# A change to a kernel

A Trainium2 kernel in raw Bass for eight cores. Each change is traced through the code before it is run; then its result is given, and at the end why.

## The inputs

From the reference program:

~~~python
D_MODEL = 1024
BATCH = 16
SEQ = 2048
DEPTH = 2
N_META = 16
HEAD_DIM = 64
N_Q_HEADS = D_MODEL // HEAD_DIM
N_KV_HEADS = N_Q_HEADS // 4
GQA_GROUP = N_Q_HEADS // N_KV_HEADS
WINDOW = 128
BLOCK = 128
POOL_WINDOWS = (2, 4, 8, 16)
N_POOL_GROUPS = len(POOL_WINDOWS)
POOL_GROUP_DIM = D_MODEL // N_POOL_GROUPS
D_FF = ((8 * D_MODEL // 3 + 255) // 256) * 256
N_MIXERS = 2
N_ATTN_LAYERS = (DEPTH + 1) // N_MIXERS
N_POOL_LAYERS = DEPTH // N_MIXERS
QKV_DIM = (N_Q_HEADS + 2 * N_KV_HEADS) * HEAD_DIM
RMS_EPS = 1e-6
NEG_INF = -1e30
kernel_name = 'hybrid_window_gqa_multiscale_pool_macaron'
def setup_inputs(seed: int = 0) -> dict:
    key = jax.random.key(seed)
    ks = jax.random.split(key, 16)
    nrm = jax.random.normal
    f32 = jnp.float32
    return {
        'x': nrm(ks[0], (BATCH, SEQ, D_MODEL), f32),
        'meta_tokens': nrm(ks[1], (N_META, D_MODEL), f32),
        'ffn_norm': 1.0 + 0.02 * nrm(ks[2], (DEPTH, 2, D_MODEL), f32),
        'w_gate_up': nrm(ks[3], (DEPTH, 2, D_MODEL, 2 * D_FF), f32) * D_MODEL ** -0.5,
        'w_down': nrm(ks[4], (DEPTH, 2, D_FF, D_MODEL), f32) * D_FF ** -0.5,
        'mixer_norm': 1.0 + 0.02 * nrm(ks[5], (DEPTH, D_MODEL), f32),
        'w_qkv': nrm(ks[6], (N_ATTN_LAYERS, D_MODEL, QKV_DIM), f32) * D_MODEL ** -0.5,
        'q_norm': 1.0 + 0.02 * nrm(ks[7], (N_ATTN_LAYERS, HEAD_DIM), f32),
        'k_norm': 1.0 + 0.02 * nrm(ks[8], (N_ATTN_LAYERS, HEAD_DIM), f32),
        'sink_logit': nrm(ks[9], (N_ATTN_LAYERS, N_Q_HEADS), f32),
        'w_o': nrm(ks[10], (N_ATTN_LAYERS, N_Q_HEADS * HEAD_DIM, D_MODEL), f32) * (N_Q_HEADS * HEAD_DIM) ** -0.5,
        'w_pool_in': nrm(ks[11], (N_POOL_LAYERS, D_MODEL, D_MODEL), f32) * D_MODEL ** -0.5,
        'w_pool_group': nrm(ks[12], (N_POOL_LAYERS, N_POOL_GROUPS, POOL_GROUP_DIM, POOL_GROUP_DIM), f32) * POOL_GROUP_DIM ** -0.5,
        'pool_scale': 1.0 + 0.02 * nrm(ks[13], (N_POOL_LAYERS, D_MODEL), f32),
        'w_pool_out': nrm(ks[14], (N_POOL_LAYERS, D_MODEL, D_MODEL), f32) * D_MODEL ** -0.5,
    }
~~~

## The kernel

This version passes the check below. Parts that the changes do not touch are left out, as marked.

~~~python
import numpy as np
from contextlib import ExitStack
import concourse.bass as bass
import concourse.mybir as mybir
from concourse.bass_utils import run_bass_kernel_spmd
F32 = mybir.dt.float32
BF16 = mybir.dt.bfloat16
AF = mybir.ActivationFunctionType
ALU = mybir.AluOpType
AX = mybir.AxisListType
D = 1024
SEQ = 2048
NM = 16
L = SEQ + NM
KC = 8
NJ = 22
EPS = 1e-6
# ... lines 18 to 21 left out
    def __init__(self, name, lo=None, hi=None, grp=None, excl=False):
# ... lines 23 to 28 left out
        self.lo = lo
        self.hi = hi
        self.ov = []
class Op:
    __slots__ = ("idx", "eng", "thr", "fn", "dur", "deps", "sem", "inc", "nbytes", "val", "end", "done", "tag")
    def __init__(self, idx, eng, thr, fn, dur, deps, sem, inc, nbytes):
        self.idx = idx
        self.eng = eng
        self.thr = thr
        self.fn = fn
        self.dur = dur
        self.deps = deps
        self.sem = sem
        self.inc = inc
        self.nbytes = nbytes
# ... lines 44 to 52 stand in the diff
        self.tag = ""
        self.bufs = []
        self.semkeys = []
    def buf(self, name, lo=None, size=None, grp=None, excl=False):
        b = Buf(name, lo, None if lo is None else lo + size, grp, excl)
        if lo is not None:
            for o in self.bufs:
                if o.lo < b.hi and b.lo < o.hi and (grp is None or o.grp != grp):
                    o.ov.append(b)
                    b.ov.append(o)
            self.bufs.append(b)
        return b
    def _add(self, eng, thr, fn, dur, reads, writes, sem, inc, nbytes, also):
# ... lines 66 to 83 left out
        op = Op(idx, eng, thr, fn, dur, deps, sem, inc, nbytes)
# ... lines 85 to 95 left out
    def op(self, eng, thr, fn, dur, reads=(), writes=(), also=False):
        return self._add(eng, thr, fn, dur, reads, writes, eng, 1, 0, also)
    def dma(self, eng, thr, semkey, items, nbytes, reads=(), writes=()):
        if semkey not in self.semkeys:
            self.semkeys.append(semkey)
        dur = (0.6 if eng == "pool" else 0.06) * len(items)
        return self._add(eng, thr, items, dur, reads, writes, semkey, 16 * len(items), nbytes, False)
# ... lines 103 to 167 left out
    def emit(self, order, block, semobj, last):
        ops = self.ops
        def run(e, h):
            known = {}
            for o in order[e]:
# ... lines 173 to 183 left out
                if o.nbytes:
                    for dst, src in o.fn:
                        h.dma_start(out=dst, in_=src).then_inc(semobj[o.sem], 16)
# ... lines 187 to 194 left out
        def _(h):
            run("pe", h)
        @block.scalar
        def _(h):
            run("act", h)
        @block.vector
        def _(h):
            run("dve", h)
        @block.gpsimd
        def _(h):
# ... lines 205 to 207 left out
def t_dve(n):
    return 0.16 + n / 960.0
def t_act(n):
    return 0.2 + n / 1200.0
KS = 4
JS = [(0, 4), (4, 8), (8, 12), (12, 17), (17, 22)]
U0 = [(0, 400), (400, 384), (784, 256)]
U1 = [(1040, 512), (1552, 512)]
# ... lines 216 to 224 stand in the diff
        return nc.dram_tensor(name, list(shape), F32, kind="ExternalInput").ap()
    xT = din("xT", [2, 128, KC, L])
    wgu = din("wgu", [4, 128, NJ, 2048])
    wd = din("wd", [4, 128, KC, NJ * 128])
    cst_d = din("cst", [128, 208])
# ... lines 230 to 234 left out
    wq_d = din("wq", [128, KC, D])
# ... lines 236 to 244 left out
    R = Rec()
    with ExitStack() as st:
        ent = st.enter_context
        TOT = 220928
        sb = ent(nc.sbuf_tensor("sb", [128, TOT // 4], F32))
        ps = ent(nc.psum_tensor("ps", [128, 8, 512], F32))
        def carve(off, nbytes, dt=F32):
            a = sb[:, off // 4:(off + nbytes) // 4]
            return a.bitcast(BF16) if dt == BF16 else a
# ... lines 254 to 256 left out
            def take(self, nbytes, dt=F32):
                off = self.at
                self.at += (nbytes + 31) // 32 * 32
                assert self.at <= TOT, (self.at, TOT)
                return off, carve(off, nbytes, dt)
        ar = Area(0)
        _, CST = ar.take(832)
        _, IDF = ar.take(512)
        _, IDB = ar.take(256, BF16)
        _, ONE = ar.take(256, BF16)
        gains = CST[:, 0:48].rearrange("p (g k) -> p g k", k=KC)
# ... lines 268 to 273 left out
        nhalf = CST[:, 139:140]
        invc = CST[:, 140:204].rearrange("p (g e) -> p g e", e=16)
        Bc = R.buf("cst")
        BPS = [R.buf("ps%d" % i, excl=True) for i in range(8)]
        XNo, XN = ar.take(KC * 1040 * 2, BF16)
        ACo, AC = ar.take(NJ * 1040 * 2, BF16)
        NW = 5
# ... lines 281 to 297 stand in the diff
        rot = {}
        def nxt(key, n):
            v = rot.get(key, 0)
            rot[key] = (v + 1) % n
            return v
        HB = {}
        def h_new(stage, s, t0, t1):
# ... lines 305 to 307 left out
        def h_bufs(stage, s, t0, t1, m=None):
            if stage < 0:
                return []
            out = []
            got = 0
            for a, b, bufs in HB[(stage, s)]:
                if a < t1 and t0 < b:
                    got += min(b, t1) - max(a, t0)
                    out += bufs if m is None else [bufs[m]]
            assert got == t1 - t0, (stage, s, t0, t1, got)
            return out
        def h_ap(stage, s, t0, t1):
# ... lines 320 to 339 stand in the diff
            blk = [(min(i * m, n - m), m) for i in range(nb)]
            i = nxt("rr", 2)
            ra, bra = RA[i]
            rb, brb = RB[i]
            def mm(h):
                for j, (a, w) in enumerate(blk):
                    for k in range(kc):
                        ins = h.matmul(ps[:w, bk, 508 + j:509 + j], lhsT=Sv[:, k, a:a + w], rhs=ONE[:, 0:1], start=(k == 0), stop=(k == kc - 1))
                return ins
            R.op("pe", thr, mm, 0.09 * nb * kc, reads=[bsq, Bc], writes=[BPS[bk]])
            R.op("dve", thr, lambda h: h.tensor_scalar(out=ra[:m, 0:nb], in0=ps[:m, bk, 508:508 + nb], scalar1=1.0 / D, scalar2=EPS, op0=ALU.mult, op1=ALU.add),
                 0.2, reads=[BPS[bk]], writes=[bra])
            R.op("pool", thr, lambda h: h.tensor_tensor(out=rb[:m, 0:nb], in0=ra[:m, 0:nb], in1=nhalf[:m, :].to_broadcast([m, nb]), op=ALU.pow),
                 0.6 + 0.15 * nb, reads=[bra, Bc], writes=[brb])
            def mt(h):
                for j, (a, w) in enumerate(blk):
# ... lines 356 to 361 stand in the diff
            nt = sum(n for _, n in tiles)
            subs = subtiles(tiles)
            XV = XN[:, 0:KC * nt].rearrange("p (k t) -> p k t", k=KC)
            AV = AC[:, 0:NJ * nt].rearrange("p (j t) -> p j t", j=NJ)
            kx = ("x", nt)
            if kx not in XNB:
                XNB[kx] = [R.buf("xn", XNo, KC * 1040 * 2, "xn%d" % nt) for _ in subs]
                ACB[kx] = [[R.buf("ac", ACo + 2 * (j * nt + a - t0), 2 * n, "ac%d" % nt) for a, n in tiles] for j in range(NJ)]
# ... lines 370 to 391 stand in the diff
                w = nxt("w", NW)
                Wv = Wt[w][1][:, 0:2048].rearrange("p (g k c) -> p g k c", g=2, k=KC)
                R.dma("pool", "W", "w%d" % w, [(Wt[w][1][:, 0:2048], wgu[f, :, j, :])], 128 * 2048 * 4, reads=[H1[1][1]] if first and j == 1 else [H1[4][1]] if first and j == 2 else [], writes=[BW[w]])
                for ti, (a, n) in enumerate(tiles):
                    pg = nxt("gu", 2)
                    for g in range(2):
                        for k0 in range(0, KC, KS):
                            def mm(h, g=g, pg=pg, a=a, n=n, Wv=Wv, k0=k0):
                                for k in range(k0, k0 + KS):
                                    ins = h.matmul(ps[:, 2 * pg + g, :n], lhsT=Wv[:, g, k, :], rhs=XV[:, k, a - t0:a - t0 + n], start=(k == 0), stop=(k == KC - 1))
                                return ins
                            R.op("pe", "F", mm, t_pe(*[n] * KS), reads=[BW[w]] + xbufs(a, n), writes=[BPS[2 * pg + g]])
                    t = nxt("t", NT)
                    T = Tt[t][1]
                    R.op("act", "F", lambda h, pg=pg, n=n, T=T: h.activation(out=T[:, :n], in_=ps[:, 2 * pg, :n], func=AF.Tanh, scale=0.5),
                         t_act(n), reads=[BPS[2 * pg]], writes=[BT[t]])
                    R.op("dve", "F", lambda h, pg=pg, n=n, T=T: h.scalar_tensor_tensor(out=T[:, :n], in0=T[:, :n], scalar=1.0, in1=ps[:, 2 * pg, :n], op0=ALU.add, op1=ALU.mult),
                         t_dve(n), reads=[BT[t], BPS[2 * pg]], writes=[BT[t]])
                    R.op("dve", "F", lambda h, pg=pg, n=n, T=T, j=j, a=a: h.tensor_tensor(out=AV[:, j, a - t0:a - t0 + n], in0=T[:, :n], in1=ps[:, 2 * pg + 1, :n], op=ALU.mult),
                         t_dve(n), reads=[BT[t], BPS[2 * pg + 1]], writes=[ACB[kx][j][ti]])
            hb = h_new(dst, s, t0, t0 + nt)
            for m in range(KC):
# ... lines 414 to 420 stand in the diff
                    bk = nxt("dn", 3)
                    for j0, j1 in JS:
                        def mm(h, j0=j0, j1=j1, bk=bk, a=a, n=n, Wv=Wv):
                            for j in range(j0, j1):
                                ins = h.matmul(ps[:, bk, :n], lhsT=Wv[:, j, :], rhs=AV[:, j, a - t0:a - t0 + n], start=(j == 0), stop=(j == NJ - 1))
                            return ins
                        R.op("pe", "F", mm, t_pe(*[n] * (j1 - j0)), reads=[BW[w]] + [ACB[kx][j][ti] for j in range(j0, j1)], writes=[BPS[bk]])
                    R.op("dve", "F", lambda h, bk=bk, a=a, n=n, Rv=Rv: h.scalar_tensor_tensor(
# ... lines 429 to 437 stand in the diff
            return a, R.buf(name, off, nbytes)
        Ko, Kt = am.take(2 * L * 2, BF16)
        Kt = Kt.rearrange("p (r t) -> p r t", r=2)
        Vo, Vt = am.take(17 * 512, BF16)
        Vt = Vt.rearrange("p (b r x d) -> p b r x d", b=17, r=2, x=2)
# ... lines 443 to 445 left out
        QKV0 = am.at
        BK = [R.buf("K%d" % b, Ko, 4 * L, "K") for b in range(17)]
        BV = [R.buf("V%d" % b, Vo, 17 * 512, "V") for b in range(17)]
        aq = Area(QKV0)
        WQ, BWQ = mtake(aq, "wq", 16384, BF16)
        WQ = WQ.rearrange("p (k c) -> p k c", k=KC)
        WKV, BWKV = mtake(aq, "wkv", 8192, BF16)
# ... lines 453 to 460 stand in the diff
        KN = [mtake(aq, "kn%d" % i, 1024) for i in range(2)]
        QS = [mtake(aq, "qs%d" % i, 2048, BF16) for i in range(2)]
        CX = [mtake(aq, "cx%d" % i, 128) for i in range(2)]
        CY = [mtake(aq, "cy%d" % i, 128) for i in range(2)]
        at = Area(QKV0)
        WO, BWO = mtake(at, "wo", 16384, BF16)
        WO = WO.rearrange("p (k c) -> p k c", k=KC)
# ... lines 468 to 470 left out
        BMM, Bbmm = mtake(at, "bmm", 64)
        NB0, Bnb0 = mtake(at, "nb0", 64)
        QT = [mtake(at, "qt%d" % i, 2048, BF16) for i in range(2)]
        TM = [mtake(at, "tm%d" % i, 6144) for i in range(2)]
        TMM, BTMM = mtake(at, "tmm", 2048)
        PT = [mtake(at, "pt%d" % i, 3072, BF16) for i in range(4)]
        PM = [mtake(at, "pm%d" % i, 1024, BF16) for i in range(2)]
# ... lines 478 to 489 stand in the diff
                R.op("dve", "M", lambda h: h.memset(Vm, 0.0), 0.3, writes=[BVm])
            blocks = [(0, 16)] + [(16 + 128 * i, 128) for i in range(16)]
            def qkv(b):
                ks, nk = blocks[b]
                i = b % 2
                hq, bhq = HQ[i]
                Hb = hq[:, 0:KC * nk].rearrange("p (k t) -> p k t", k=KC)
# ... lines 497 to 518 stand in the diff
                            ins = h.matmul(ps[:nk, bk, :], lhsT=xv[:, k, :], rhs=W_[:, k, c0:c0 + 512], start=(k == 0), stop=(k == KC - 1))
                        return ins
                    R.op("pe", "M", mm, t_pe(*[512] * 8), reads=[bxq, bw], writes=[BPS[bk]])
                    R.op("act", "M", lambda h, bk=bk, r0=r0: h.activation(out=raw[:nk, r0:r0 + 512], in_=ps[:nk, bk, :], func=AF.Copy),
                         t_act(512), reads=[BPS[bk]], writes=[braw], also=bk < 6)
                yield
# ... lines 525 to 534 stand in the diff
                kn, bkn = KN[i]
                qn, bqn = QN[i]
# ... lines 537 to 544 stand in the diff
                qs, bqs = QS[i]
                qv = qs[:, 0:8 * nk]
                def mk(h):
                    for r in range(2):
                        ins = h.transpose(ps[:, 6, 128 * r:128 * r + nk], kn[:nk, 128 * r:128 * r + 128], IDF[:nk, :nk])
                    return ins
                R.op("pe", "M", mk, 0.6, reads=[bkn, Bc], writes=[BPS[6]])
                tb = ps[:, 7, :].bitcast(BF16)
                def mq(h):
                    for c in range(8):
                        ins = h.transpose(tb[:, 128 * c:128 * c + nk], qn[:nk, 128 * c:128 * c + 128], IDB[:nk, :nk])
# ... lines 556 to 563 left out
                if b == 0:
                    for r in range(2):
                        for x in range(2):
                            lo = 64 * x
# ... lines 568 to 629 left out
                    def mm(h, bks=bks, kks=kks, nk=nk):
                        for x in range(2):
                            ins = h.matmul(ps[:nk, bks[x], :W], lhsT=Kt[64 * x:64 * x + 64, p, kks:kks + nk], rhs=qv[64 * x:64 * x + 64, p * W:p * W + W], start=True, stop=True)
                        return ins
# ... lines 634 to 662 left out
                    def mm(h, r=r, kb=kb, last=last):
                        for bk in (6, 7):
                            for x in range(2):
                                kv = 2 * p + x
                                if r == 0:
                                    w = (Vm if bk == 6 else ONE[:, 0:64])[32 * kv:32 * kv + 32, :]
                                    ins = h.matmul(ps[64 * x:64 * x + 64, bk, :W], lhsT=w, rhs=pm[32 * kv:32 * kv + 32, :W], start=True, stop=False,
                                                   tile_position=(32 * kv, 64 * x))
                                else:
                                    nk = blocks[kb][1]
                                    w = Vt[:nk, kb, p, x, :] if bk == 6 else ONE[:nk, 0:64]
                                    pt = PT[o["pt"][x]][0]
                                    ins = h.matmul(ps[64 * x:64 * x + 64, bk, :W], lhsT=w, rhs=pt[:nk, (r - 1) * 512:(r - 1) * 512 + W], start=False, stop=last,
                                                   tile_position=(0, 64 * x))
                        return ins
# ... lines 678 to 691 left out
            def fin(o, ri):
                b, nq, p = o["b"], o["nq"], o["p"]
                W = 4 * nq
                rd, brd = RD[ri]
                g0 = 0 if b == 0 else (b - 1) // 2 * 256 + 16
                ng = 16 if b == 0 else 256
# ... lines 698 to 701 left out
                R.op("dve", "M", lambda h: h.tensor_tensor(
                    out=ov[:, 4 * p:4 * p + 4, a0:a0 + nq], in0=od[:, :W].rearrange("p (g a) -> p g a", g=4), in1=rd[:, :W].rearrange("p (g a) -> p g a", g=4), op=ALU.mult),
                    t_dve(W), reads=[bod, brd], writes=[BOT], also=not first_o)
                if p == 1 and b % 2 == 0:
                    oproj(g0, ng, ov)
# ... lines 707 to 713 stand in the diff
                    def mm(h, m=m, bk=bk):
                        for c in range(8):
                            ins = h.matmul(ps[:, bk, :ng], lhsT=WO[:, c, 128 * m:128 * m + 128], rhs=ov[:, c, :], start=(c == 0), stop=(c == 7))
                        return ins
# ... lines 718 to 724 stand in the diff
            for qb, p in work:
                cur = scores(qb, p, prev)
                if fins is not None:
                    fin(*fins)
                fins = None
# ... lines 730 to 737 left out
        ap_ = Area(MIX)
        WI, BWI = mtake(ap_, "wi", 16384, BF16)
        WI = WI.rearrange("p (k c) -> p k c", k=KC)
        WP, BWP = mtake(ap_, "wp", 16384, BF16)
        WP = WP.rearrange("p (k c) -> p k c", k=KC)
# ... lines 743 to 755 stand in the diff
        WT, BWT = mtake(aw, "wt", 16384, BF16)
        WT = WT.rearrange("p (k c) -> p k c", k=KC)
        WG, BWG = mtake(aw, "wg", 4096, BF16)
        WG = WG.rearrange("p (k c) -> p k c", k=KC)
        SC, BSC = mtake(aw, "sc", 4096)
        def poolmix(s):
            src, dst = 3, 4
# ... lines 763 to 767 left out
            for m in range(KC):
                for gg in range(2):
                    bk = 4 + nxt("p", 4)
                    def mm(h, m=m, gg=gg, bk=bk):
                        for g2 in range(2):
                            g = 2 * gg + g2
                            for kk in range(2):
                                ins = h.matmul(ps[:, bk, 256 * g2:256 * g2 + 256], lhsT=WT[:, 2 * g + kk, 128 * m:128 * m + 128], rhs=WG[:, 2 * g + kk, :],
                                               start=(kk == 0), stop=(kk == 1))
                        return ins
# ... lines 778 to 799 stand in the diff
                        t_dve(n), reads=[BHP, BPS[bk], Bc], writes=[BXP], also=k > 0)
                for ch in range(KC):
                    g = ch // 2
                    hw = 1 << g
                    ui = ch % 2
                    U, bu = UU[ui]
                    bk = 4 + nxt("p", 4)
                    def mm(h, ch=ch, bk=bk, n=n, Xv=Xv):
                        for k in range(KC):
                            ins = h.matmul(ps[:, bk, :n], lhsT=WI[:, k, 128 * ch:128 * ch + 128], rhs=Xv[:, k, :], start=(k == 0), stop=(k == KC - 1))
                        return ins
# ... lines 811 to 818 left out
                    cur, bcur = U, bu
# ... lines 820 to 822 left out
                    while w_ <= hw:
                        T, bt = TT[lv % 2]
                        ln -= w_
                        R.op("dve", "M", lambda h, cur=cur, T=T, w_=w_, ln=ln: h.tensor_tensor(out=T[:, 0:ln], in0=cur[:, 0:ln], in1=cur[:, w_:w_ + ln], op=ALU.add),
                             t_dve(ln), reads=[bcur], writes=[bt])
                        cur, bcur = T, bt
                        w_ *= 2
# ... lines 830 to 836 stand in the diff
                        R.op("dve", "M", lambda h, U=U, ch=ch, hw=hw, Pv=Pv: h.tensor_tensor(out=Pv[:, ch, 0:hw], in0=PS_[:, 0:hw], in1=U[:, 8:8 + hw], op=ALU.subtract),
                             0.15, reads=[BPSM, bu], writes=[BPL[ch]])
                    if o1 == L and hw > 1:
                        nr = hw - 1
                        tb = no - nr
                        R.op("dve", "M", lambda h, cur=cur, g=g, hw=hw, nr=nr, tb=tb: h.tensor_tensor(out=PS_[:, 0:nr], in0=cur[:, 8 + tb - hw:8 + tb - hw + nr], in1=invc[:, g, 8:8 + nr], op=ALU.mult),
# ... lines 843 to 846 left out
                for m in range(KC):
                    ri = nxt("pr", 6)
                    rv, brv = PR[ri]
                    R.dma("sp", "ML", "pr%d" % ri, [(rv[:, 0:no], h_ap(src, s, o0, o1)[:, m, :])], 128 * no * 4, reads=h_bufs(src, s, o0, o1, m), writes=[brv])
                    bk = 4 + nxt("p", 4)
                    def mm(h, m=m, bk=bk, no=no, Pv=Pv):
                        for c in range(8):
                            ins = h.matmul(ps[:, bk, :no], lhsT=WP[:, c, 128 * m:128 * m + 128], rhs=Pv[:, c, :], start=(c == 0), stop=(c == 7))
                        return ins
# ... lines 856 to 862 stand in the diff
            for tiles in ((U0L if f == 3 else U0), U1):
                ffn_unit(s, f, tiles, src, dst)
        ffn(0, 0)
        ffn(1, 0)
# ... lines 867 to 880 left out
        sems = {k: ent(nc.semaphore("s_" + k)) for k in ["pe", "act", "dve", "pool", "sp"]}
# ... lines 882 to 967 left out
    for core in range(8):
# ... lines 969 to 977 left out
    res = run_bass_kernel_spmd(nc, in_maps, core_ids=list(range(8)))
    out = np.empty((16, SEQ, D), f)
    for core in range(8):
# ... lines 981 to 983 left out
~~~

## The check

Each version is built for the chip and then run in the instruction-level simulator with its race detector on. The run must end, and the outputs must be finite and agree with the reference within bounds. A version can fail by a data race, a semaphore race, a deadlock, NaN or inf, wrong values, a read of memory that it has not written, or a refusal by the build. The simulator fills memory that was never written with NaN and refuses most reads of bytes that still belong to an earlier tile. The race detector takes semaphore waits and drains, with what follows from them, as order. Queue order serves between TensorE's matmuls and transposes, except in the row-tile case below; on another engine it does not order a compute instruction's write after an earlier compute instruction's read, whatever the distance. It also counts as data races, when nothing orders them, two engines on one PSUM bank and 32-partition quadrant, reads included; two matmuls from different row tiles of one tiling mode into one bank and quadrant; and two Pool instructions in which different Q7 cores both read or both write the same 16 partitions, the cores being counted from each operand's start partition. A wait on an engine's compute instruction covers its earlier compute instructions. Most reads of SBUF or PSUM bytes last written under another tensor's name are refused, padding included.

## Change 1, to the kernel above

~~~diff
--- before.py
+++ after.py
@@ -44,9 +44,9 @@
         self.val = None
         self.end = None
         self.done = False
-PRIO = {"C": 0, "MW": 1, "MQ": 1, "ML": 1, "MS": 2, "M": 3, "N": 4, "NL": 5, "R": 6, "S": 7, "W": 8, "F": 9}
+PRIO = {"C": 0, "Q": 5, "MW": 1, "MQ": 1, "MT": 4, "ML": 1, "MS": 2, "M": 3, "N": 4, "NL": 5, "R": 6, "S": 7, "W": 8, "F": 9}
 SEMLAT = 0.15
-LEAD = {("dve", "F"): 0.3, ("act", "F"): 0.3}
+LEAD = {}
 class Rec:
     def __init__(self):
         self.ops = []
@@ -216,9 +216,11 @@
 U0L = [(16, 512), (528, 512)]
 def subtiles(tiles):
     t0 = tiles[0][0]
-    n = sum(x for _, x in tiles)
-    s = 208 if n == 1040 else 256
-    return [(t0 + i, s) for i in range(0, n, s)]
+    if t0 == 0:
+        return [(0, 144), (144, 256), (400, 256), (656, 256), (912, 128)]
+    return [(t0 + i, 256) for i in range(0, 1024, 256)]
+def blocks_of(t0, t1):
+    return [(b, a, n) for b, a, n in [(0, 0, 16)] + [(i + 1, 16 + 128 * i, 128) for i in range(16)] if t0 <= a < t1]
 def build_program(ffns=4):
     nc = bass.Bass("TRN2", target_bir_lowering=False, dynamic_dma_scratch_size=8192)
     def din(name, shape):
@@ -281,17 +283,26 @@
         Wt = [ar.take(5632, BF16) for _ in range(NW)]
         NR = 3
         Rt = [ar.take(4160) for _ in range(NR)]
-        HNs = [(ar.take(8192)[1], R.buf("hn")) for _ in range(2)]
+        HN = (ar.take(8192)[1], R.buf("hn"))
         NT = 2
         Tt = [ar.take(2048) for _ in range(NT)]
-        SQo, SQ = ar.take(4096, BF16)
-        _, SA = ar.take(2048)
+        SQo, SQ = ar.take(4160, BF16)
+        FA = (ar.take(4160)[1], R.buf("fa"))
+        FS = [(ar.take(2080, BF16)[1], R.buf("fs")) for _ in range(2)]
+        MC, RC, BRC = {}, {}, {}
+        for k in range(5):
+            for s_ in range(2):
+                x = ar.take(136)[1]
+                MC[(k, s_)], RC[(k, s_)] = x[:, 0:17], x[:, 17:34]
+                BRC[(k, s_)] = [R.buf("rc") for _ in range(17)]
         RA = [(ar.take(32)[1], R.buf("ra")) for _ in range(2)]
         RB = [(ar.take(32)[1], R.buf("rb")) for _ in range(2)]
         BW = [R.buf("w%d" % i) for i in range(NW)]
         BR = [R.buf("r%d" % i) for i in range(NR)]
+        Rt.append((SQo, carve(SQo, 4160)))
+        BR.append(R.buf("r3", SQo, 4160))
         BT = [R.buf("t%d" % i) for i in range(NT)]
-        BSQ, BSA = R.buf("sq"), R.buf("sa")
+        BSQ = R.buf("sq", SQo, 4160)
         XNB = {}
         ACB = {}
         MIX = ar.at
@@ -320,20 +331,62 @@
             return xT[s, :, :, t0:t1] if stage < 0 else hd[stage][s][:, :, t0:t1]
         H1 = [(carve(MIX + 12288 * i, 8192), R.buf("h1_%d" % i, MIX + 12288 * i, 8192)) for i in range(5)]
         S1 = [(carve(MIX + 12288 * i + 8192, 4096, BF16), R.buf("s1_%d" % i, MIX + 12288 * i + 8192, 4096)) for i in range(5)]
-        H1[0] = HNs[1]
+        H1[0] = HN
         for i in range(5):
-            Hv = H1[i][0][:, 0:KC * 208].rearrange("p (k t) -> p k t", k=KC)
-            R.dma("sp", "C", "h1_%d" % i, [(Hv, xT[0, :, :, 208 * i:208 * i + 208])], 128 * KC * 208 * 4, writes=[H1[i][1]])
+            a, n = subtiles(U0)[i]
+            Hv = H1[i][0][:, 0:KC * n].rearrange("p (k t) -> p k t", k=KC)
+            R.dma("sp", "C", "h1_%d" % i, [(Hv, xT[0, :, :, a:a + n])], 128 * KC * n * 4, writes=[H1[i][1]])
             if i == 0:
                 R.dma("sp", "C", "cst", [(CST, cst_d), (IDF, idn_d)], 150000, writes=[Bc])
         R.op("dve", "C", lambda h: h.memset(ONE, 1.0), 0.2, writes=[Bc], also=True)
         R.op("act", "C", lambda h: h.activation(out=SQ[:, 0:8], in_=ONE[:, 0:8], func=AF.Tanh), 1.5, reads=[Bc], writes=[BSQ])
         R.op("dve", "C", lambda h: h.tensor_copy(out=IDB, in_=IDF), 0.2, reads=[Bc], writes=[Bc])
-        def add_chunks(Sv, n, thr, bsq, sa, bsa):
-            av = sa[:, 0:2 * n].rearrange("p (k t) -> p k t", k=2)
-            for o, x, y, rd, wr, m in ((av, Sv[:, 0:2, :], Sv[:, 2:4, :], [bsq], bsa, 2 * n), (av, av, Sv[:, 4:6, :], [bsq, bsa], bsa, 2 * n),
-                                       (av, av, Sv[:, 6:8, :], [bsq, bsa], bsa, 2 * n), (Sv[:, 0, :], av[:, 0, :], av[:, 1, :], [bsa], bsq, n)):
-                R.op("pool", thr, lambda h, o=o, x=x, y=y: h.tensor_tensor(out=o, in0=x, in1=y, op=ALU.add), 0.3 + m * 0.0019, reads=rd, writes=[wr])
+        def stats(key, t0, t1, acc, bacc, bk, thr):
+            bl = blocks_of(t0, t1)
+            mc, rc, brc = MC[key], RC[key], [BRC[key][b] for b, _, _ in bl]
+            def mm(h):
+                for i, (b, a, n) in enumerate(bl):
+                    ins = h.matmul(ps[:n, bk, 500 + i:501 + i], lhsT=acc[:, a - t0:a - t0 + n], rhs=ONE[:, 0:1], start=True, stop=True)
+                return ins
+            R.op("pe", thr, mm, 0.07 * len(bl) + 0.1, reads=[bacc, Bc], writes=[BPS[bk]])
+            for i0, i1 in ([(0, 1)] if bl[0][2] == 16 else []) + [(sum(x[2] == 16 for x in bl), len(bl))]:
+                if i0 < i1:
+                    n, b = bl[i0][2], bl[i0][0]
+                    R.op("dve", thr, lambda h, i0=i0, i1=i1, n=n, b=b: h.tensor_scalar(
+                        out=mc[:n, b:b + i1 - i0], in0=ps[:n, bk, 500 + i0:500 + i1], scalar1=1.0 / D, scalar2=EPS, op0=ALU.mult, op1=ALU.add),
+                        0.2, reads=[BPS[bk]], writes=brc[i0:i1])
+                    R.op("pool", thr, lambda h, i0=i0, i1=i1, n=n, b=b: h.tensor_tensor(
+                        out=rc[:n, b:b + i1 - i0], in0=mc[:n, b:b + i1 - i0], in1=nhalf[:n, :].to_broadcast([n, i1 - i0]), op=ALU.pow),
+                        0.6 + 0.17 * (i1 - i0), reads=brc[i0:i1] + [Bc], writes=brc[i0:i1])
+        def square_add(m, src, bsrc, n, acc, ring, name, thr):
+            a_, ba = acc
+            if m == 0:
+                R.op("act", thr, lambda h: h.activation(out=a_[:, :n], in_=src, func=AF.Square), t_act(n), reads=[bsrc], writes=[ba])
+                return None
+            q_, bq = ring[nxt(name, 2)]
+            R.op("act", thr, lambda h: h.activation(out=q_[:, :n], in_=src, func=AF.Square), t_act(n), reads=[bsrc], writes=[bq])
+            o_, bo = (a_, ba) if m < KC - 1 else (q_, bq)
+            R.op("pool", thr, lambda h: h.tensor_tensor(out=o_[:, :n], in0=a_[:, :n], in1=q_[:, :n], op=ALU.add), 0.25 + 0.00145 * n, reads=[ba, bq], writes=[bo])
+            return q_, bq
+        def rows(key, t0, t1, bk, thr):
+            rc = RC[key]
+            todo = []
+            at = 0
+            for b, a, n in blocks_of(0, L):
+                if a < t1 and t0 < a + n:
+                    lo = max(0, t0 - a)
+                    hi = min(n, t1 - a)
+                    todo.append((b, n, lo, hi, at))
+                    at += hi - lo
+            def mt(h):
+                for b, n, lo, hi, at in todo:
+                    v = rc[:n, b:b + 1].to_broadcast([n, 128])
+                    if hi - lo == n:
+                        ins = h.transpose(ps[:, bk, at:at + n], v, IDF[:n, :n])
+                    else:
+                        ins = h.matmul(ps[:, bk, at:at + hi - lo], lhsT=v, rhs=IDF[:n, lo:hi], start=True, stop=True)
+                return ins
+            R.op("pe", thr, mt, 0.22 * len(todo), reads=[BRC[key][x[0]] for x in todo] + [Bc], writes=[BPS[bk]])
         def rms_rows(Sv, n, bk, thr, bsq, kc=1):
             nb = -(-n // 128)
             m = -(-n // nb)
@@ -356,6 +409,7 @@
                     ins = h.transpose(ps[:, bk, a:a + w], rb[:w, j:j + 1].to_broadcast([w, 128]), IDF[:w, :w])
                 return ins
             R.op("pe", thr, mt, 0.25 * nb, reads=[brb, Bc], writes=[BPS[bk]])
+        late = []
         def ffn_unit(s, f, tiles, src, dst):
             t0 = tiles[0][0]
             R.tag = "ffn%d.%d.%d" % (s, f, t0 > 600)
@@ -370,22 +424,24 @@
             bx = XNB[kx]
             first = (s, f, t0) == (0, 0, 0)
             for i, (a, n) in enumerate(subs):
-                hi = i if first else nxt("hn", 2)
-                (hn, bhn), (sq, bsq), nb = (HNs[hi], (SQ, BSQ), 3) if not first else (H1[i], S1[i], 3 + 4 * (i % 2))
+                (hn, bhn), (sq, bsq), nb = (HN, (SQ, BSQ), 3) if not first else (H1[i], S1[i], 3 + 4 * (i % 2))
                 Hv = hn[:, 0:KC * n].rearrange("p (k t) -> p k t", k=KC)
                 Sv = sq[:, 0:KC * n].rearrange("p (k t) -> p k t", k=KC)
                 if not first:
-                    R.dma("sp", "NL", "hn%d" % hi, [(Hv, h_ap(src, s, a, a + n))], 128 * KC * n * 4, reads=h_bufs(src, s, a, a + n), writes=[bhn])
-                for q in range(2):
-                    R.op("act", "N", lambda h, Hv=Hv, Sv=Sv, q=q: h.activation(out=Sv[:, 4 * q:4 * q + 4, :], in_=Hv[:, 4 * q:4 * q + 4, :], func=AF.Square),
-                         t_act(4 * n), reads=[bhn], writes=[bsq], also=q > 0)
-                if not first:
-                    add_chunks(Sv, n, "N", bsq, SA, BSA)
-                rms_rows(Sv, n, nb, "N", bsq, KC if first else 1)
+                    R.dma("sp", "NL", "hn", [(Hv, h_ap(src, s, a, a + n))], 128 * KC * n * 4, reads=h_bufs(src, s, a, a + n), writes=[bhn])
+                if src < 0:
+                    for q in range(2):
+                        R.op("act", "N", lambda h, Hv=Hv, Sv=Sv, q=q: h.activation(out=Sv[:, 4 * q:4 * q + 4, :], in_=Hv[:, 4 * q:4 * q + 4, :], func=AF.Square),
+                             t_act(4 * n), reads=[bhn], writes=[bsq], also=q > 0)
+                    rms_rows(Sv, n, nb, "N", bsq, KC)
+                else:
+                    rows((src, s), a, a + n, nb, "N")
                 for k in range(KC):
                     R.op("dve", "N", lambda h, k=k, a=a, n=n, Hv=Hv, nb=nb: h.scalar_tensor_tensor(
                         out=XV[:, k, a - t0:a - t0 + n], in0=Hv[:, k, :], scalar=gains[:, f, k:k + 1], in1=ps[:, nb, :n], op0=ALU.mult, op1=ALU.mult),
                         t_dve(n), reads=[bhn, BPS[nb], Bc], writes=[bx[i]], also=k > 0)
+            if late:
+                late.pop()()
             def xbufs(a, n):
                 return [bx[i] for i, (c, m) in enumerate(subs) if c < a + n and a < c + m]
             for j in range(NJ):
@@ -414,7 +470,7 @@
                 w = nxt("w", NW)
                 Wv = Wt[w][1][:, 0:2816].rearrange("p (j c) -> p j c", j=NJ)
                 R.dma("pool", "W", "w%d" % w, [(Wt[w][1][:, 0:2816], wd[f, :, m, :])], 128 * 2816 * 4, writes=[BW[w]])
-                r = nxt("r", NR)
+                r = nxt("r", NR if src < 0 else NR + 1)
                 Rv = Rt[r][1][:, 0:nt]
                 R.dma("sp", "R", "rl%d" % r, [(Rv, h_ap(src, s, t0, t0 + nt)[:, m, :])], 128 * nt * 4, reads=h_bufs(src, s, t0, t0 + nt, m), writes=[BR[r]])
                 for ti, (a, n) in enumerate(tiles):
@@ -429,9 +485,13 @@
                         out=Rv[:, a - t0:a - t0 + n], in0=ps[:, bk, :n], scalar=0.25, in1=Rv[:, a - t0:a - t0 + n], op0=ALU.mult, op1=ALU.add),
                         t_dve(n), reads=[BPS[bk], BR[r]], writes=[BR[r]], also=ti > 0)
                 if dst < 5:
+                    acc = square_add(m, Rv, BR[r], nt, FA, FS, "fs", "Q")
+                if dst < 5:
                     R.dma("sp", "S", "rs%d" % r, [(hd[dst][s][:, m, t0:t0 + nt], Rv)], 128 * nt * 4, reads=[BR[r]], writes=[hb[m]])
                 else:
                     R.dma("sp", "S", "rs%d" % r, [(outT[s, :, m, t0 - NM:t0 - NM + nt], Rv)], 128 * nt * 4, reads=[BR[r]], writes=[hb[m]])
+            if dst < 5:
+                late.append(lambda: stats((dst, s), t0, t0 + nt, *acc, 3, "Q"))
         am = Area(MIX)
         def mtake(area, name, nbytes, dt=F32):
             off, a = area.take(nbytes, dt)
@@ -453,8 +513,6 @@
         WKV = WKV.rearrange("p (k c) -> p k c", k=KC)
         HQ = [mtake(aq, "hq%d" % i, KC * 128 * 4) for i in range(2)]
         RAW = [mtake(aq, "raw%d" % i, 6144) for i in range(2)]
-        QA, BQA = mtake(aq, "qa", 1024)
-        SB = [mtake(aq, "sb%d" % i, 2048, BF16) for i in range(2)]
         XQ = [mtake(aq, "xq%d" % i, 2048, BF16) for i in range(2)]
         SF, BSF = mtake(aq, "sf", 2560, BF16)
         QN = [mtake(aq, "qn%d" % i, 2048, BF16) for i in range(2)]
@@ -478,12 +536,14 @@
         RD = [mtake(at, "rd%d" % i, 2048) for i in range(2)]
         OD = [mtake(at, "od%d" % i, 2048) for i in range(2)]
         OT, BOT = mtake(at, "ot", 8 * 256 * 2, BF16)
-        RS = [mtake(at, "res%d" % i, 1024) for i in range(8)]
+        RS = [mtake(at, "res%d" % i, 1024) for i in range(6)]
+        OA = mtake(at, "oa", 1024)
+        OS = [mtake(at, "os%d" % i, 512, BF16) for i in range(2)]
         BQD = [[R.buf("qd") for _ in range(17)] for _ in range(2)]
         def attention(s, first):
             src, dst = 0, 1
             R.tag = "qkv%d" % s
-            R.dma("pool", "MW", "mwq", [(WQ, wq_d)], 128 * 8192 * 4, reads=[XNB[("x", 1040)][4]] if first else [], writes=[BWQ])
+            R.dma("pool", "MW", "mwq", [(WQ, wq_d)], 128 * 8192 * 4, writes=[BWQ])
             R.dma("pool", "MW", "mwkv", [(WKV, wkv_d)], 128 * 4096 * 4, writes=[BWKV])
             if first:
                 R.op("dve", "M", lambda h: h.memset(Km, 0.0), 0.3, writes=[BKm])
@@ -497,22 +557,15 @@
                 R.dma("sp", "ML", "hq%d" % i, [(Hb, h_ap(src, s, ks, ks + nk))], 128 * KC * nk * 4, reads=h_bufs(src, s, ks, ks + nk), writes=[bhq])
                 yield
                 raw, braw = RAW[i]
-                sb_, bsb = SB[i]
-                sv = sb_[:, 0:KC * nk].rearrange("p (k t) -> p k t", k=KC)
                 xq_, bxq = XQ[i]
                 xv = xq_[:, 0:KC * nk].rearrange("p (k t) -> p k t", k=KC)
-                R.op("act", "M", lambda h: h.activation(out=sv, in_=Hb, func=AF.Square), t_act(8 * nk), reads=[bhq], writes=[bsb])
                 R.op("dve", "M", lambda h: h.tensor_tensor(out=xv, in0=Hb, in1=gains[:, 4, :].rearrange("p (k o) -> p k o", o=1).to_broadcast([128, KC, nk]), op=ALU.mult),
                      t_dve(8 * nk), reads=[bhq, Bc], writes=[bxq])
-                add_chunks(sv, nk, "M", bsb, QA, BQA)
                 yield
-                R.op("pe", "M", lambda h: h.matmul(ps[:nk, 7, 0:1], lhsT=sv[:, 0, :], rhs=ONE[:, 0:1], start=True, stop=True), 0.1, reads=[bsb, Bc], writes=[BPS[7]])
                 cx, bcx = CX[i]
                 cy, bcy = CY[i]
-                R.op("dve", "M", lambda h: h.tensor_scalar(out=cx[:nk, 20:21], in0=ps[:nk, 7, 0:1], scalar1=1.0 / D, scalar2=EPS, op0=ALU.mult, op1=ALU.add),
-                     0.2, reads=[BPS[7]], writes=[bcx])
-                R.op("dve", "M", lambda h: h.tensor_scalar(out=cx[:nk, 21:22], in0=cx[:nk, 20:21], scalar1=64.0 * EPS, scalar2=None, op0=ALU.mult),
-                     0.2, reads=[bcx], writes=[bcx])
+                R.op("dve", "M", lambda h: h.tensor_scalar(out=cx[:nk, 20:21], in0=MC[(src, s)][:nk, b:b + 1], scalar1=64.0 * EPS, scalar2=None, op0=ALU.mult),
+                     0.2, reads=[BRC[(src, s)][b]], writes=[bcx])
                 for bk, W_, bw, c0, r0 in ((6, WKV, BWKV, 0, 1024), (4, WQ, BWQ, 0, 0), (5, WQ, BWQ, 512, 512)):
                     def mm(h, bk=bk, W_=W_, c0=c0):
                         for k in range(KC):
@@ -525,10 +578,10 @@
                 R.op("act", "M", lambda h: h.activation(out=SF[:nk, :], in_=raw[:nk, 0:1280], func=AF.Square), t_act(1280), reads=[braw], writes=[BSF])
                 R.op("dve", "M", lambda h: h.tensor_reduce(out=cx[:nk, 0:20], in_=SF[:nk, :].rearrange("p (h d) -> p h d", d=64), axis=AX.X, op=ALU.add),
                      t_dve(1280), reads=[BSF, bcx], writes=[bcx])
-                R.op("dve", "M", lambda h: h.tensor_scalar(out=cx[:nk, 0:20], in0=cx[:nk, 0:20], scalar1=cx[:nk, 21:22], scalar2=None, op0=ALU.add),
+                R.op("dve", "M", lambda h: h.tensor_scalar(out=cx[:nk, 0:20], in0=cx[:nk, 0:20], scalar1=cx[:nk, 20:21], scalar2=None, op0=ALU.add),
                      0.2, reads=[bcx], writes=[bcx])
-                R.op("pool", "M", lambda h: h.tensor_tensor(out=cy[:nk, 0:21], in0=cx[:nk, 0:21], in1=nhalf[:nk, :].to_broadcast([nk, 21]), op=ALU.pow),
-                     3.7, reads=[bcx, Bc], writes=[bcy])
+                R.op("pool", "M", lambda h: h.tensor_tensor(out=cy[:nk, 0:20], in0=cx[:nk, 0:20], in1=nhalf[:nk, :].to_broadcast([nk, 20]), op=ALU.pow),
+                     4.4, reads=[bcx, Bc], writes=[bcy])
                 yield
                 R.op("dve", "M", lambda h: h.tensor_tensor(out=cy[:nk, 0:20], in0=cy[:nk, 0:20], in1=cvec[:nk, :], op=ALU.mult),
                      0.2, reads=[bcy, Bc], writes=[bcy])
@@ -537,8 +590,8 @@
                 R.op("dve", "M", lambda h: h.tensor_tensor(out=kn[:nk, :].rearrange("p (h d) -> p h d", d=64), in0=raw[:nk, 1024:1280].rearrange("p (h d) -> p h d", d=64),
                                                            in1=cy[:nk, 16:20].rearrange("p (h o) -> p h o", o=1).to_broadcast([nk, 4, 64]), op=ALU.mult),
                      t_dve(256), reads=[braw, bcy], writes=[bkn])
-                R.op("act", "M", lambda h: h.activation(out=Vt[:nk, b, :, :, :].rearrange("p r x d -> p (r x d)"), in_=raw[:nk, 1280:1536], func=AF.Identity, scale=cy[:nk, 20:21]),
-                     t_act(256) + 0.1, reads=[braw, bcy], writes=[BV[b]])
+                R.op("act", "M", lambda h: h.activation(out=Vt[:nk, b, :, :, :].rearrange("p r x d -> p (r x d)"), in_=raw[:nk, 1280:1536], func=AF.Identity, scale=RC[(src, s)][:nk, b:b + 1]),
+                     t_act(256) + 0.1, reads=[braw, BRC[(src, s)][b]], writes=[BV[b]])
                 R.op("dve", "M", lambda h: h.tensor_tensor(out=qn[:nk, :].rearrange("p (h d) -> p h d", d=64), in0=raw[:nk, 0:1024].rearrange("p (h d) -> p h d", d=64),
                                                            in1=cy[:nk, 0:16].rearrange("p (h o) -> p h o", o=1).to_broadcast([nk, 16, 64]), op=ALU.mult),
                      t_dve(1024), reads=[braw, bcy], writes=[bqn])
@@ -707,7 +760,7 @@
             def oproj(g0, ng, ov):
                 hb = h_new(dst, s, g0, g0 + ng)
                 for m in range(KC):
-                    ri = nxt("res", 8)
+                    ri = nxt("res", 6)
                     rv, brv = RS[ri]
                     R.dma("sp", "ML", "res%d" % ri, [(rv[:, 0:ng], h_ap(src, s, g0, g0 + ng)[:, m, :])], 128 * ng * 4, reads=h_bufs(src, s, g0, g0 + ng, m), writes=[brv])
                     bk = 4 + nxt("s", 2)
@@ -718,7 +771,9 @@
                     R.op("pe", "M", mm, t_pe(*[ng] * 8), reads=[BWO, BOT], writes=[BPS[bk]])
                     R.op("dve", "M", lambda h, bk=bk, rv=rv: h.tensor_tensor(out=rv[:, 0:ng], in0=ps[:, bk, :ng], in1=rv[:, 0:ng], op=ALU.add),
                          t_dve(ng), reads=[BPS[bk], brv], writes=[brv])
+                    acc = square_add(m, rv[:, 0:ng], brv, ng, OA, OS, "os", "MT")
                     R.dma("sp", "MS", "ress%d" % ri, [(hd[dst][s][:, m, g0:g0 + ng], rv[:, 0:ng])], 128 * ng * 4, reads=[brv], writes=[hb[m]])
+                stats((dst, s), g0, g0 + ng, *acc, 4 + nxt("s", 2), "MT")
             work = [(qb, p) for qb in range(-1, 16) for p in range(2)]
             prev = None
             fins = None
@@ -743,13 +798,13 @@
         tmpo = ap_.at
         HP, BHP = mtake(ap_, "hp", KC * 430 * 4)
         XP, BXP = mtake(ap_, "xp", KC * 430 * 2, BF16)
-        SP_, BSP = mtake(ap_, "sp", KC * 430 * 2, BF16)
         PLo, PL = ap_.take(KC * 414 * 2, BF16)
         BPL = [R.buf("pl%d" % i, PLo, KC * 414 * 2, "PL") for i in range(KC)]
         UU = [mtake(ap_, "u%d" % i, 1792) for i in range(2)]
         TT = [mtake(ap_, "tt%d" % i, 1792) for i in range(2)]
         PR = [mtake(ap_, "pr%d" % i, 1664) for i in range(6)]
-        PA, BPA = mtake(ap_, "pa", 3456)
+        PA = mtake(ap_, "pa", 1600)
+        PQ = [mtake(ap_, "pq%d" % i, 800, BF16) for i in range(2)]
         PS_, BPSM = mtake(ap_, "psm", 128)
         print(ap_.at, at.at, aq.at)
         aw = Area(tmpo)
@@ -778,22 +833,17 @@
                     R.op("pe", "M", mm, t_pe(*[256] * 4), reads=[BWT, BWG], writes=[BPS[bk]])
                     R.op("dve", "M", lambda h, m=m, gg=gg, bk=bk: h.tensor_tensor(out=WI[:, m, 512 * gg:512 * gg + 512], in0=ps[:, bk, :], in1=SC[:, 512 * gg:512 * gg + 512], op=ALU.mult),
                          t_dve(512), reads=[BPS[bk], BSC], writes=[BWI], also=m + gg > 0)
-            outs = [(0, 413), (413, 826), (826, 1239), (1239, 1652), (1652, 2064)]
+            outs = [(0, 272), (272, 656), (656, 1040), (1040, 1424), (1424, 1808), (1808, 2064)]
             for o0, o1 in outs:
                 no = o1 - o0
                 i0, i1 = max(0, o0 - 8), min(L, o1 + 8)
                 n = i1 - i0
                 Hv = HP[:, 0:KC * n].rearrange("p (k t) -> p k t", k=KC)
-                Sv = SP_[:, 0:KC * n].rearrange("p (k t) -> p k t", k=KC)
                 Xv = XP[:, 0:KC * n].rearrange("p (k t) -> p k t", k=KC)
                 Pv = PL[:, 0:KC * no].rearrange("p (k t) -> p k t", k=KC)
                 R.dma("sp", "ML", "hp", [(Hv, h_ap(src, s, i0, i1))], 128 * KC * n * 4, reads=h_bufs(src, s, i0, i1), writes=[BHP])
-                for q in range(4):
-                    R.op("act", "M", lambda h, q=q, Hv=Hv, Sv=Sv: h.activation(out=Sv[:, 2 * q:2 * q + 2, :], in_=Hv[:, 2 * q:2 * q + 2, :], func=AF.Square),
-                         t_act(2 * n), reads=[BHP], writes=[BSP], also=q > 0)
                 bk = 4 + nxt("p", 4)
-                add_chunks(Sv, n, "M", BSP, PA, BPA)
-                rms_rows(Sv, n, bk, "M", BSP)
+                rows((src, s), i0, i1, bk, "M")
                 for k in range(KC):
                     R.op("dve", "M", lambda h, k=k, n=n, Hv=Hv, Xv=Xv, bk=bk: h.scalar_tensor_tensor(
                         out=Xv[:, k, :], in0=Hv[:, k, :], scalar=gains[:, 5, k:k + 1], in1=ps[:, bk, :n], op0=ALU.mult, op1=ALU.mult),
@@ -830,7 +880,7 @@
                         lv += 1
                     R.op("dve", "M", lambda h, cur=cur, U=U, ch=ch, hw=hw, no=no, Pv=Pv: h.scalar_tensor_tensor(
                         out=Pv[:, ch, :], in0=cur[:, 8 - hw:8 - hw + no], scalar=0.5 / hw, in1=U[:, 8:8 + no], op0=ALU.mult, op1=ALU.subtract),
-                        t_dve(no), reads=[bcur, bu, BSP], writes=[BPL[ch]])
+                        t_dve(no), reads=[bcur, bu], writes=[BPL[ch]])
                     if o0 == 0:
                         R.op("dve", "M", lambda h, cur=cur, g=g, hw=hw: h.tensor_tensor(out=PS_[:, 0:hw], in0=cur[:, 8 - hw:8], in1=invc[:, g, 0:hw], op=ALU.mult),
                              0.15, reads=[bcur, Bc], writes=[BPSM])
@@ -856,7 +906,9 @@
                     R.op("pe", "M", mm, t_pe(*[no] * 8), reads=[BWP] + BPL, writes=[BPS[bk]])
                     R.op("dve", "M", lambda h, bk=bk, rv=rv, no=no: h.tensor_tensor(out=rv[:, 0:no], in0=ps[:, bk, :no], in1=rv[:, 0:no], op=ALU.add),
                          t_dve(no), reads=[BPS[bk], brv], writes=[brv])
+                    acc = square_add(m, rv[:, 0:no], brv, no, PA, PQ, "pq", "MT")
                     R.dma("sp", "MS", "prs%d" % ri, [(hd[dst][s][:, m, o0:o1], rv[:, 0:no])], 128 * no * 4, reads=[brv], writes=[hb[m]])
+                stats((dst, s), o0, o1, *acc, 4 + nxt("p", 4), "MT")
         def ffn(s, f):
             src = (-1, 1, 2, 4)[f]
             dst = (0, 2, 3, 5)[f]
~~~

### Trace

**Step 1. Hunks.**
- `PRIO` gains "Q" and "MT"; `LEAD` becomes empty.
- `subtiles` becomes 144/256/256/256/128 at t0 = 0, otherwise 256 × 4; `blocks_of` is new.
- One `HN` replaces two; `SQ` grows to 4160 and is aliased by `Rt[3]`; `FA`, `FS`, `MC`, `RC`, `BRC` are new; `SA` goes.
- The h1 loads take the new sizes; `add_chunks` gives way to `stats`, `square_add`, `rows`.
- `ffn_unit` uses `rows` when `src >= 0`, has a `late` queue, ring "r" of 3 or 4, and squares each residual if `dst < 5`.
- Attention loses `QA` and `SB`; cx column 20 comes from `MC`, V scale from `RC`; RS goes to 6, with `OA` and `OS`; the WQ load loses a read.
- Poolmix loses `SP_`, gains `PA` and `PQ`, and gets six output ranges; its `rows` uses banks 4..7.

**Step 2. Space.** Before: 2·8192 + 4096 + 2048 = 22528. After: 8192 + 4160 + 4160 + 2·2080 + 10·160 (136 rounded to 32) = 22272. MIX moves down 256. In the `at` area, −2·1024 + 1024 + 2·512 = 0. `aq` and `ap_` shrink. No limit is approached more closely than before.

**Step 3. Shapes of the new tiles.** `HN` holds 2048 fp32 = 8·256. `SQ` has 2080 bf16 against 2048 needed. `FA` has 1040 fp32 and `FS` 1040 bf16, for nt = 1040. `OS` has 256 bf16 for ng = 256. `PA` has 400 fp32 and `PQ` 400 bf16 for no ≤ 384. `HP` needs 8·400 of 8·430. `PR` has 416 ≥ 384. Everything fits.

**Step 4. Do `SQ` and `Rt[3]` collide?** `BR.append(R.buf("r3", SQo, 4160))` and `BSQ = R.buf("sq", SQo, 4160)` overlap with no group, so `buf` puts each in the other's `ov`. `SQ` is used only at `src < 0`, and there the ring is `NR` = 3, so slot 3 appears only from f ≥ 1. Both printed f = 0 calls are recorded first. The keys "rl3" and "rs3" are registered by `semkeys.append`. Both views belong to tensor `sb`, so no name changes.

**Step 5. `square_add` by hand.** At m = 0, Square goes into `a_` (fp32) and None is returned. At m = 1, Square goes into q0 and Pool does `a_ = a_ + q0`. At m = 7 the output is `q_`, returned with `bq`. The caller's `acc` is therefore a bf16 sum of all eight chunks. `a_`, `q_`, `o_` and `src` are locals of each call, so the lambdas bind correctly. Pool touches SBUF only, starting at partition 0. ScalarE reads `Rv` after the last VectorE write through `BR[r]`, and the slot's next load is recorded later against that read.

**Step 6. `stats`, FFN unit at t0 = 0.** There are nine blocks, in columns 500..508 of bank 3, below 512. Each is its own start/stop group, so clearing bits harms none of its neighbours, since nothing adds again. The ranges are (0,1) with n = 16 and (1,9) with n = 128. For (0,16) in attention the list is (0,1) and (1,1), and `i0 < i1` drops the second. At t0 = 1040: (0,8). VectorE writes `mc[:n]`, Pool reads it through the same `brc` buffers and writes `rc`; `nhalf` exists already. Rows 16..127 of column 0 stay unwritten, but every reader takes `[:n]` or `[:nk]` with 16.

**Step 7. Could bank 3's start flag break a gate-up sum?** Gate-up uses banks 2·pg + g, bank 3 included, in two halves. The Trainium skill's PSUM page says `first_mm` clears bits over the whole bank and written quadrants. `late.pop()()` sits after the norm loop and before the j loop, so stats is recorded outside any open group, and bank 3 is `excl=True` with `writes=[BPS[bk]]`. Its successors are ordered behind it. In attention and poolmix, stats follows all eight output projections, again with its own exclusive bank 4..7. The extra `nxt("s", 2)` only flips which of banks 4 and 5 follows; the score matmuls still take `bks[x]` per x. How scores picks `bks` is left out.

**Step 8. `rows` by hand.** FFN (0,144): block 0 (16 columns) and block 1 (128), at 0 and 16. (912,128): block 8 only. (1040,256): blocks 9 and 10. All full. Poolmix first range 0..280: blocks 0, 1, 2 full and block 3 with lo = 0, hi = 8, a matmul against `IDF[:128, 0:8]`. Middle 264..664: block 2 with lo = 120, then three full blocks, then 8 columns: 8 + 384 + 8 = 400. Last 1800..2064: 8 + 256 = 264. `lhsT=v` and `rhs` are both fp32, giving out[p, c] = rc[lo + c], which is right. The first operand of `h.transpose` is already such a broadcast. Do K = 16 and K = 128 matmuls into one bank count as different row tiles? They start at the same row and are not two tiles of one tiling mode; the columns are disjoint and nothing accumulates between them.

**Step 9. Attention algebra.** Formerly cx[21] = 64·EPS·(ms + eps); now cx[20] holds it, from `MC`, which Pool does not overwrite because `rc` is separate. The V scale was (ms + eps)^−0.5, now `RC` column b. The blocks of `qkv` and of `blocks_of` carry the same numbering. Pow over 20 columns matches the following multiply by `cvec`.

**Step 10. Does `late` run before its readers?** The lambda captures that unit's `dst, s, t0, nt, acc`. ffn(0,0) U0 is popped in U1; its U1 is popped in ffn(1,0) U0; ffn(1,0) U0 in its U1. The U1 entry of ffn(1,0) waits for the next FFN unit. Attention on s = 0 is covered by the printed lines. Attention on s = 1 needs an FFN unit recorded between, and poolmix needs one after each f = 2 call. The call order is left out. A direct f = 1 to f = 2 on one sequence works: U0's norm needs blocks 0..8 only, and U1's entry is popped before U1's norm. `acc` sits in `FS`, which is untouched until after the pop.

**Step 11. Removed waits.** The dropped `XNB` read on the WQ load was an extra hold; `BWQ` overlaps the `H1`/`S1` ranges through `ov`, so the reuse stays ordered. `BSP` vanishes with its buffer. The new ranges tile 0..2064, so the `h_bufs` assertion holds for f = 3 from 16. `XNB` has five buffers for 1040 and four for 1024. rms_rows at n = 144 gives two blocks of 72.

**Step 12. Scheduling.** Dependencies point backwards in recorded order, so the printed lines form no cycle. How `LEAD` and `PRIO` are looked up is left out.

**Step 13. Weighing.** No printed line gives a fault. The riskiest new access is the read of `RC`/`MC` for a unit's second half, closed for attention on s = 0 by `late.pop()()` in the following FFN unit and for the rest dependent on the unseen call order. Were that order wrong, unwritten statistics would be read first. The forecast is a pass.

Verdict before the run: it passes the check (chance of passing: 77 in 100).

### Result

The version passed the check. It also gave the right result on a Trainium2 chip.

## Why change 1 passed

A near version failed with a data race:

~~~text
PsumBankConflict: PSUM bank conflict (core 0): PE WRITE(ps) and the earlier PE WRITE(ps) both use PSUM bank 6, partitions 0-31, and nothing orders them: the earlier instruction is PE instruction #14183 and engine PE is only synchronized with PE instructions through #14166. PSUM collision: two Tensor Engine matmuls from different row tiles (stationary operands at SBUF partitions 96 and 0, tiling mode 32x128) write the same PSUM bank quadrant (partitions 0-127 and 0-127) without ordering. The PE array runs different row tiles of one tiling mode concurrently; on trn2 this is NRT error 1004 (PSUM_COLLISION) at 4 or more fp32 columns per matmul and silently wrong sums at 1-2 columns.
[cut]
~~~

From that version to this one (the hunks that bear on the fault; 8 others are left out):

~~~diff
--- before.py
+++ after.py
@@ -373,16 +375,17 @@
             for b, a, n in blocks_of(0, L):
                 if a < t1 and t0 < a + n:
-                    lo = max(0, t0 - a) // 32 * 32
+                    lo = max(0, t0 - a)
                     hi = min(n, t1 - a)
-                    todo.append((b, lo, hi, at))
-                    if not at:
-                        skip = t0 - (a + lo)
+                    todo.append((b, n, lo, hi, at))
                     at += hi - lo
             def mt(h):
-                for b, lo, hi, at in todo:
-                    ins = h.transpose(ps[:, bk, at:at + hi - lo], rc[lo:hi, b:b + 1].to_broadcast([hi - lo, 128]), IDF[lo:hi, lo:hi])
+                for b, n, lo, hi, at in todo:
+                    v = rc[:n, b:b + 1].to_broadcast([n, 128])
+                    if hi - lo == n:
+                        ins = h.transpose(ps[:, bk, at:at + n], v, IDF[:n, :n])
+                    else:
+                        ins = h.matmul(ps[:, bk, at:at + hi - lo], lhsT=v, rhs=IDF[:n, lo:hi], start=True, stop=True)
                 return ins
             R.op("pe", thr, mt, 0.22 * len(todo), reads=[BRC[key][x[0]] for x in todo] + [Bc], writes=[BPS[bk]])
-            return skip
         def rms_rows(Sv, n, bk, thr, bsq, kc=1):
             nb = -(-n // 128)
@@ -838,8 +844,8 @@
                 R.dma("sp", "ML", "hp", [(Hv, h_ap(src, s, i0, i1))], 128 * KC * n * 4, reads=h_bufs(src, s, i0, i1), writes=[BHP])
                 bk = 4 + nxt("p", 4)
-                sk = rows((src, s), i0, i1, bk, "M")
+                rows((src, s), i0, i1, bk, "M")
                 for k in range(KC):
-                    R.op("dve", "M", lambda h, k=k, n=n, Hv=Hv, Xv=Xv, bk=bk, sk=sk: h.scalar_tensor_tensor(
-                        out=Xv[:, k, :], in0=Hv[:, k, :], scalar=gains[:, 5, k:k + 1], in1=ps[:, bk, sk:sk + n], op0=ALU.mult, op1=ALU.mult),
+                    R.op("dve", "M", lambda h, k=k, n=n, Hv=Hv, Xv=Xv, bk=bk: h.scalar_tensor_tensor(
+                        out=Xv[:, k, :], in0=Hv[:, k, :], scalar=gains[:, 5, k:k + 1], in1=ps[:, bk, :n], op0=ALU.mult, op1=ALU.mult),
                         t_dve(n), reads=[BHP, BPS[bk], Bc], writes=[BXP], also=k > 0)
                 for ch in range(KC):
~~~

The riskiest place is `rows`, which puts several PE writes side by side in one PSUM bank. The near version sliced the stationary operand: `rc[lo:hi, b:b + 1].to_broadcast([hi - lo, 128])`, with `lo` rounded to 32. With the output ranges printed for the passing version (the near version's are not shown), the poolmix range 264..664 gave 32 rows at partition 96 from block 2 (`lo` 120 rounded to 96), three full blocks, and 8 rows at partition 0 from block 6. The first and last are different 32-row tiles of the array writing one bank over all 128 partitions.

The message reports that pattern: stationary operands at partitions 96 and 0, mode 32x128, bank 6, unordered. It does not name the source line. The pair is likely such a head and tail, since the four middle ranges all have both and poolmix rotates banks 4 to 7.

The deciding rule is in the PSUM skill page and in the message, which agree: different row tiles of one tiling mode may not write one bank and quadrant unordered. The passing version keeps `v = rc[:n, b:b + 1].to_broadcast([n, 128])` and selects columns with `rhs=IDF[:n, lo:hi]`. Every operand then starts at partition 0 with 16 or 128 rows, so no second row tile exists. A chip run of the near version: not run.

The trace in hindsight. The forecast was right. Step 8 decided it: it found partial blocks kept as full-height operands, 8 + 384 + 8 = 400 columns in the middle range, and asked the row-tile question, closing it because the matmuls "start at the same row".

Step 4 is false in "`SQ` is used only at `src < 0`": the warm-up Tanh also writes `SQ[:, 0:8]` with `writes=[BSQ]`. It is recorded before any FFN unit, so the conclusion holds. Step 1 is false in "gains `PA` and `PQ`": `PA` was there before with 3456 bytes and shrinks to 1600, and only `PQ` is new; no later step rests on it.

Steps 10 and 12 rested on left-out lines, the call order and the priority lookup. The pass settles the doubt over late statistics in the simulator, and the chip result was right as well. Step 13 ranked that ordering above the row-tile risk.

To carry over. When a change slices the contraction rows of small matmuls or transposes that write one PSUM bank and quadrant, list each stationary operand's start partition and row count, and check that no two are different row tiles of one tiling mode with nothing ordering them. Selecting columns through the moving operand, with all operands at partition 0, avoided it here.
